# A change to a kernel

A Trainium2 kernel in Tile. Each change is traced through the code before it is run; then its result is given, and at the end why.

## The inputs

From the reference program:

~~~python
D_MODEL = 1024
BATCH = 1
SEQ = 128
DEPTH = 2
DEC_BATCH = 1
DEC_SEQ = 512
PAST_LEN = 128
GRID_W = 64
N_EVEN = (DEPTH + 1) // 2
N_ODD = DEPTH // 2
HEAD_DIM = 64
N_HEADS = 8
N_KV_HEADS = 2
GROUP = N_HEADS // N_KV_HEADS
ATT_WIDTH = N_HEADS * HEAD_DIM
KV_WIDTH = N_KV_HEADS * HEAD_DIM
WINDOW = 128
BLK = 128
ROPE_BASE = 10000.0
CONV_CH = 512
CONV_K = 31
IN_EVEN = ATT_WIDTH + 2 * KV_WIDTH + 2 * CONV_CH
MIX_EVEN = ATT_WIDTH + CONV_CH
LRU_WIDTH = 1024
LRU_BLOCKS = 8
LRU_BW = LRU_WIDTH // LRU_BLOCKS
LRU_CONV_K = 4
LRU_C = 8.0
D_FF = 4 * D_MODEL
EPS = 1e-6
NEG_INF = -1e30
kernel_name = "hybrid_dit_swa_conformer_rglru_step"
~~~

The reference program's inputs, by name, type and shape:

~~~text
x_prompt: float32 [1, 128, 1024]
x_sample: float32 [1, 512, 1024]
c: float32 [1, 1024]
cache_k: float32 [1, 1, 128, 2, 64]
cache_v: float32 [1, 1, 128, 2, 64]
state_lru: float32 [1, 1, 2, 1024]
c_ctx: float32 [1024]
w_mod: float32 [2, 1024, 6144]
b_mod: float32 [2, 6144]
norm_mix: float32 [2, 1024]
norm_ffn: float32 [2, 1024]
w_ff1: float32 [2, 1024, 4096]
w_ff2: float32 [2, 4096, 1024]
att_in: float32 [1, 1024, 1792]
att_out: float32 [1, 1024, 1024]
att_sink: float32 [1, 8]
conv_w: float32 [1, 31, 512]
conv_b: float32 [1, 512]
conv_norm_g: float32 [1, 512]
conv_norm_b: float32 [1, 512]
lru_in: float32 [1, 1024, 2048]
lru_out: float32 [1, 1024, 1024]
lru_conv_w: float32 [1, 4, 1024]
lru_conv_b: float32 [1, 1024]
lru_wa: float32 [1, 2, 8, 128, 128]
lru_ba: float32 [1, 2, 1024]
lru_wx: float32 [1, 2, 8, 128, 128]
lru_bx: float32 [1, 2, 1024]
lru_lam: float32 [1, 2, 1024]
final_norm: float32 [1024]
~~~

## The kernel

This version passes the check below. Parts that the changes do not touch are left out, as marked.

~~~python
from contextlib import ExitStack, contextmanager
from itertools import count
import numpy as np
import concourse.bass as bass
import concourse.tile as tile
from concourse import mybir
from concourse._compat import with_exitstack
F32 = mybir.dt.float32
F32R = mybir.dt.float32r
AF = mybir.ActivationFunctionType
ALU = mybir.AluOpType
PSUM = bass.MemoryType.PSUM
VEC = {}
_o = 0
for _n, _w in [("cond", 16), ("norm_mix", 16), ("norm_ffn", 16), ("final_norm", 8), ("b_mod", 96),
               ("conv_w", 124), ("conv_b", 4), ("cn_g", 4), ("cn_b", 4), ("lconv_w", 32), ("lconv_b", 8),
               ("ba", 16), ("bx", 16), ("lam", 16), ("state", 16), ("sink", 8)]:
    VEC[_n] = (_o, _o + _w)
    _o += _w
NVEC = _o
KSLOT = {0: (0, 3), 1: (0, 4), 2: (1, 5), 3: (2, 5)}
MSLOT = {0: (3, 6), 1: (1, 5), 2: (1, 5), 3: (0, 3)}
SLOT = [0, 1, 3, 4]
SWAP16 = [(i + 16) % 32 for i in range(32)]
XW = 644
def hy(v):
    return v.rearrange("p (h t) -> p h t", h=2)
@with_exitstack
def backbone(ctx, tc, vecs, xT, wmod, w_att, w_ao, w_ff1, w_ff2, w_li, w_lo, w_lg, w_cv, kcT, vc,
             ident_d, mask_d, rope_d, yo, nkT, nvT, nst):
    nc = tc.nc
    const = ctx.enter_context(tc.tile_pool(name="const", bufs=1))
    wp = ctx.enter_context(tc.tile_pool(name="wp", bufs=1))
    hp = ctx.enter_context(tc.tile_pool(name="hp", bufs=1))
    ps = ctx.enter_context(tc.tile_pool(name="ps", bufs=1, space=PSUM, reuse_waits="tile"))
    spare, turn_ = [], count()
    @contextmanager
    def third():
        with tc.tile_pool(name="p3", bufs=1, space=PSUM, reuse_waits="tile") as pool:
            spare.append(pool)
            yield
            spare.pop()
    def P2():
        if spare and next(turn_) % 3 == 2:
            return spare[0].tile([128, 2, 512], F32, name="p3", tag="p3")
        return ps.tile([128, 2, 512], F32, name="p2", tag="p2", bufs=2)
    def P1():
        return ps.tile([128, 512], F32, name="p1", tag="p1", bufs=2)
    def f32(ap):
        return ap.bitcast(F32)
    def sub_lo(out, full, hi):
        nc.vector.tensor_tensor(out, full, f32(hi), op=ALU.subtract)
    vt = const.tile([128, NVEC], F32, name="vt")
    nc.sync.dma_start(vt, vecs)
    def V(name):
        a, b = VEC[name]
        return vt[:, a:b]
    ident = const.tile([128, 128], F32, name="ident")
    ones = const.tile([128, 128], F32, name="ones")
    nc.vector.memset(ones, 1.0)
    x = const.tile([128, 8, 640], F32, name="x")
    R = const.tile([128, 2, 320], F32, name="R")
    more, unit_ = [], count()
    def raw_unit(ap):
        if more and next(unit_) % 4 == 3:
            raw = more[0].tile([128, 1024], F32, name="wraw", tag="wraw")
        else:
            raw = wp.tile([128, 1024], F32, name="wraw", tag="wraw", bufs=3)
        nc.sync.dma_start(raw, ap)
        return raw
    def parts_tile():
        return tuple(wp.tile([128, 1024], F32R, name=n, tag=n, bufs=3) for n in ("whi", "wlo"))
    def split(hi, lo, raw):
        nc.scalar.activation(hi, raw, AF.Copy)
        sub_lo(lo, raw, hi)
    def weights(ap, offset=4000, own=None):
        with tc.high_priority(offset=offset):
            raw = raw_unit(ap)
            hi, lo = parts_tile() if own is None else (own[:, 0], own[:, 1])
            split(hi, lo, raw)
        return hi, lo
    def halved(h, l, n=320, e=640):
        return (h[:, 0:n], h[:, n:e]), (l[:, 0:n], l[:, n:e])
    def mm(o, w, v, start=False, stop=False, **kw):
        nc.tensor.matmul(o, w, v, start=start, stop=stop, **kw)
    def product(p, wh, wl, cols, rhs):
        n = len(cols)
        for i, (c, ((ha, hb), (la, lb))) in enumerate(zip(cols, rhs)):
            s, e = i == 0, i == n - 1
            cs = slice(c * 128, c * 128 + 128)
            a, b = p[:, 0, 0:ha.shape[1]], p[:, 1, 0:hb.shape[1]]
            mm(a, wh[:, cs], ha, start=s)
            mm(a, wh[:, cs], la)
            mm(b, wh[:, cs], hb, start=s)
            mm(b, wh[:, cs], lb)
            mm(a, wl[:, cs], ha, stop=e)
            mm(b, wl[:, cs], hb, stop=e)
    def product_half(o, wh, wl, cols, rhs, h, w=320):
        for i, (c, (vh, vl)) in enumerate(zip(cols, rhs)):
            cs = slice(c * 128, c * 128 + 128)
            mm(o, wh[:, cs], vh[h][:, 0:w], start=i == 0)
            mm(o, wh[:, cs], vl[h][:, 0:w])
            mm(o, wl[:, cs], vh[h][:, 0:w], stop=i == 7)
    PIECE = ((0, 0, 320, 0, 0), (1, 0, 192, 320, 0), (1, 192, 320, 512, 1))
    def add_half(n, h, src, gate):
        for q, a, b, o, s in PIECE:
            if q == h:
                v = x[:, n, o:o + b - a]
                nc.vector.scalar_tensor_tensor(v, src[:, a:b], gate[:, n, s:s + 1], v, op0=ALU.mult, op1=ALU.add)
    def add_gated(n, p, gate):
        for h in range(2):
            add_half(n, h, p[:, h], gate)
    def newton(v, r, t):
        nc.scalar.activation(r, v, AF.Abs_reciprocal_sqrt)
        nc.scalar.activation(t, r, AF.Square)
        nc.vector.scalar_tensor_tensor(t, t, -0.5, v, op0=ALU.mult, op1=ALU.mult)
        nc.vector.scalar_tensor_tensor(r, t, 1.5, r, op0=ALU.add, op1=ALU.mult)
    SEG = ((0, 512), (512, 640))
    NM = 2
    ORDER = "r0 r1 r2 g0 g1 d0 r3 b0 b1 r4 e0 s0 g2 b2 g3 d2 m0 r5 b3 r6 s2 y0 e2 m2 g5 g4 d4 r7 y2 b4 b5 e4 s4 m4 g6 g7 d6 o1 b6 b7 o0 s6 e6 m6 o2 y4 y6 o3"
    FN = 4
    TUNE = W0, WL, F1, F2, F3, CS, L0 = 5, 6, 6, 3, 5, 3, 3
    class Norm:
        def __init__(self, pool, S, shift=None):
            self.pool, self.n, self.S, self.later = pool, 0, S, []
            self.hh = hp.tile([128, 8, 642], F32R, name="hh", tag="hh")
            self.hl = hp.tile([128, 8, 642], F32R, name="hl", tag="hl")
            if shift is not None:
                self.shift(shift)
        def shift(self, v):
            nc.vector.tensor_copy(self.hh[:, :, 640:642], v)
            sub_lo(self.hl[:, :, 640:642], v, self.hh[:, :, 640:642])
        def add(self, kt):
            self.scaled(kt)
            self.square(kt)
        def scaled(self, kt):
            S, hh = self.S, self.hh
            for s, (a, b) in enumerate(SEG):
                h, v = hh[:, kt, a:b], x[:, kt, a:b]
                nc.scalar.activation(h, v, AF.Copy, scale=S[:, kt, s:s + 1])
                nc.vector.scalar_tensor_tensor(self.hl[:, kt, a:b], v, S[:, kt, s:s + 1], f32(h),
                                               op0=ALU.mult, op1=ALU.subtract)
        def square(self, kt):
            sq = self.pool.tile([128, 640], F32, name="sq", tag="t", bufs=4)
            nc.scalar.activation(sq, x[:, kt], AF.Square)
            self.n += 1
            if self.n == 1:
                self.acc = sq
            elif self.n < 8:
                nc.vector.tensor_tensor(self.acc, self.acc, sq, op=ALU.add)
            else:
                self.last = sq
        def finish(self, pool):
            if self.later is None:
                return
            nc.vector.tensor_tensor(self.acc, self.acc, self.last, op=ALU.add)
            v, t = (pool.tile([128, 2, 320], F32, name=n, tag="t", bufs=4) for n in ("nv", "nt"))
            for h in range(2):
                p = P1()
                nc.tensor.matmul(p[:, 0:320], ones, self.acc[:, h * 320:h * 320 + 320], start=True, stop=True)
                nc.vector.tensor_scalar(v[:, h], p[:, 0:320], 1.0 / 1024, 1e-6, op0=ALU.mult, op1=ALU.add)
            newton(v, R, t)
            for f in self.later:
                f()
            self.later = None
        def then(self, f):
            if self.later is None:
                f()
            else:
                self.later.append(f)
        def rhs(self, e=642):
            return [halved(self.hh[:, k], self.hl[:, k], e=e) for k in range(8)]
    class Final:
        def __init__(self, pool):
            self.pool = pool
            self.hh = hp.tile([128, 8, 640], F32, name="hf", tag="hh")
            self.sq = [pool.tile([128, 640], F32, name=f"sq{i}", tag="t", bufs=4) for i in range(2)]
        def add(self, n, t=slice(0, 640)):
            if n in (0, 7):
                nc.scalar.activation(self.sq[n // 7][:, t], x[:, n, t], AF.Square)
            else:
                q = self.pool.tile([128, 640], F32, name="sq", tag="t", bufs=4)
                nc.scalar.activation(q[:, t], x[:, n, t], AF.Square)
                nc.vector.tensor_tensor(self.sq[0][:, t], self.sq[0][:, t], q[:, t], op=ALU.add)
            nc.scalar.activation(self.hh[:, n, t], x[:, n, t], AF.Copy, scale=V("final_norm")[:, n:n + 1])
        def finish(self, h):
            st = P1()
            v, r, t = (const.tile([128, 3], F32, name=f"{n}{h}") for n in "vrt")
            nc.vector.memset(v, 1.0)
            seg = [(w, h * 320 + o) for w, o in ((128, 0), (128, 128), (64, 256))]
            for b, (w, o) in enumerate(seg):
                for i, q in enumerate(self.sq):
                    nc.tensor.matmul(st[0:w, b:b + 1], q[:, o:o + w], ones[:, 0:1], start=(i == 0), stop=(i == 1))
            for w, c in ((128, slice(0, 2)), (64, slice(2, 3))):
                nc.vector.tensor_scalar(v[0:w, c], st[0:w, c], 1.0 / 1024, 1e-6, op0=ALU.mult, op1=ALU.add)
            newton(v, r, t)
            rows = yo.rearrange("b p d -> (b p) d")
            for b, (w, o) in enumerate(seg):
                p = P2()
                for n in range(8):
                    c = n % 4 * 128
                    nc.tensor.transpose(p[0:w, n // 4, c:c + 128], self.hh[:, n, o:o + w], ident)
                y = wp.tile([128, 1024], F32, name="yo", tag="wraw", bufs=3)
                nc.scalar.activation(y[0:w, 0:512], p[0:w, 0], AF.Copy, scale=r[0:w, b:b + 1])
                nc.vector.tensor_scalar(y[0:w, 512:1024], p[0:w, 1], r[0:w, b:b + 1], None, op0=ALU.mult)
                for c in (slice(0, 512), slice(512, 1024)):
                    nc.sync.dma_start(rows[o:o + w, c], y[0:w, c])
    def normed(o, p):
        nc.vector.tensor_tensor(hy(o), p[:, :, 0:320], R, op=ALU.mult)
        bs = const.tile([128, 2], F32, name="bs", tag="bs", bufs=8)
        nc.vector.tensor_copy(bs, p[:, 1, 320:322])
        return bs
    mods = ExitStack()
    mp = mods.enter_context(tc.tile_pool(name="mp", bufs=1))
    base = mp.tile([128, 8, 32], F32, name="base")
    nc.gpsimd.memset(base, 0.0)
    sg = const.tile([128, 8, 2], F32, name="sg")
    cv = V("cond").rearrange("p (k s) -> p k s", s=2)
    nc.scalar.activation(sg, cv, AF.Sigmoid)
    nc.vector.tensor_tensor(base[:, :, 0:2], sg, cv, op=ALU.mult)
    MOD, SC = {}, {}
    def mod_tile(l, g):
        MOD[l, g] = const.tile([128, 16, 2], F32, name=f"mod{l}{g}")
        return P1()
    def mod_mm(p, raw, half, kt):
        for q in range(4):
            nc.tensor.matmul(p[32 * q:32 * q + 32, half * 256:half * 256 + 256], base[:, kt],
                             raw[:, q * 256:q * 256 + 256], start=(kt == 0), stop=(kt == 7))
    def mod_finish(l, g, half, p, pool):
        t = pool.tile([128, 256], F32, name="mt", tag="mt", bufs=1)
        nc.vector.transpose(out=t, in_=p[:, half * 256:half * 256 + 256])
        tv = t.rearrange("p (c j) -> p c j", j=32)
        m = MOD[l, g][:, half * 8:half * 8 + 8]
        o = (l * 3 + g) * 16 + half * 8
        nc.vector.tensor_tensor(m, tv[:, :, 0:2], V("b_mod")[:, o:o + 8, None].to_broadcast([128, 8, 2]), op=ALU.add)
        if (g, half) in ((0, 1), (2, 0)):
            nm = V("norm_mix" if g == 0 else "norm_ffn")[:, l * 8:l * 8 + 8, None].to_broadcast([128, 8, 2])
            s = const.tile([128, 8, 2], F32, name=f"sc{l}{g}")
            nc.vector.scalar_tensor_tensor(s, m, 1.0, nm, op0=ALU.add, op1=ALU.mult)
            SC[l, g] = s
    def mod_gen(l, g, pool):
        p = mod_tile(l, g)
        for half in (1, 0):
            for kt in range(8):
                raw = pool.tile([128, 1024], F32, name="mraw", tag="mraw", bufs=NM)
                nc.sync.dma_start(raw, wmod[l, g, half, kt])
                mod_mm(p, raw, half, kt)
                if kt == 7:
                    mod_finish(l, g, half, p, pool)
                yield
    fill = []
    def filler(n):
        while n and fill:
            try:
                next(fill[0])
                n -= 1
            except StopIteration:
                fill.pop(0)
    att = ExitStack()
    att.enter_context(third())
    ap_ = att.enter_context(tc.tile_pool(name="ap", bufs=1, reuse_waits="tile"))
    inner = att.enter_context(ExitStack())
    bp = inner.enter_context(tc.tile_pool(name="bp", bufs=1, reuse_waits="tile"))
    p0 = mod_tile(0, 0)
    def first_mods(half, ks):
        for kt in ks:
            raw = (bp if kt % 2 else mp).tile([128, 1024], F32, name="mraw", tag="m" if kt % 2 else "mraw", bufs=3 if kt % 2 else NM)
            nc.sync.dma_start(raw, wmod[0, 0, half, kt])
            mod_mm(p0, raw, half, kt)
        if kt == 7:
            mod_finish(0, 0, half, p0, mp)
    first_mods(1, range(W0))
    early = [weights(w_att[0], 0)]
    first_mods(1, range(W0, 8))
    for k in range(0, 8, 2):
        nc.sync.dma_start(x[:, k:k + 2], xT[:, k:k + 2])
    nm = Norm(ap_, SC[0, 0])
    for k in range(8):
        nm.scaled(k)
# ... lines 280 to 282 left out
    mask = bp.tile([128, 768], F32, name="mask")
    rope = bp.tile([128, 2, 512], F32, name="rope")
    kc = ap_.tile([128, 128], F32, name="kc", tag="t", bufs=4)
    vcs = ap_.tile([128, 128], F32, name="vcs", tag="t", bufs=4)
    qh = ap_.tile([128, 4, 640], F32R, name="qh")
    ql = ap_.tile([128, 4, 640], F32R, name="ql")
    kh = bp.tile([128, 768], F32R, name="kh")
    kl = bp.tile([128, 768], F32R, name="kl")
    vv = bp.tile([128, 6, 128], F32, name="vv")
    def keys(o, src):
        w = src.shape[1]
        split(kh[:, o:o + w], kl[:, o:o + w], src)
    rhs = nm.rhs()
    def att_unit(i):
        wh, wl = weights(w_att[i], 0 if i < WL else 4000)
        p = P2()
        product(p, wh, wl, range(8), rhs)
        return p
    def half(i, p, h, w=320):
        product_half(p[:, h, 0:w], *early[i], range(8), rhs, h, w)
    def shift_part(i, p):
        wh, wl = early[i]
        for c, (vh, vl) in enumerate(rhs):
            cs = slice(c * 128, c * 128 + 128)
            o, sh, sl = p[:, 1, 320:322], vh[1][:, 320:322], vl[1][:, 320:322]
            mm(o, wh[:, cs], sh, start=c == 0)
            mm(o, wh[:, cs], sl)
            mm(o, wl[:, cs], sh, stop=c == 7)
    U, Z = [], []
    def lat(t, o=0):
        return t[:, o:o + 512]
    def cxt(t, o):
        return t[:, o:o + 128]
    def conv_gen(j):
        z = Z[j]
        u = U[j]
        wv = V("conv_w")[:, j * 31:j * 31 + 31]
        nc.vector.tensor_scalar(z, u[:, 0:656], wv[:, 0:1], V("conv_b")[:, j:j + 1], op0=ALU.mult, op1=ALU.add)
        yield
        for k in range(1, 31):
            nc.vector.scalar_tensor_tensor(z, u[:, k:k + 656], wv[:, k:k + 1], z, op0=ALU.mult, op1=ALU.add)
            yield
    PE_CONV = (2, 3)
    def conv_mm(j):
        pz = P2()
        for g in range(4):
            w = bp.tile([128, 9, 128], F32, name="cw", tag="cw", bufs=2)
            nc.sync.dma_start(w, w_cv[PE_CONV.index(j), g].rearrange("p (b m) -> p b m", b=9))
            o = pz[:, g // 2, g % 2 * 164:g % 2 * 164 + 164]
            for b in range(9):
                nc.tensor.matmul(o, w[:, b], U[j][:, g, b:b + 164], start=b == 0, stop=b == 8)
                if b % 3 == 2 and b < 8:
                    yield
            zv = Z[j].rearrange("p (n s) -> p s n", s=4)
            for s in range(4):
                nc.scalar.activation(zv[32 * g:32 * g + 32, s], o[32 * s:32 * s + 32], AF.Copy)
            if g == 3:
                nc.scalar.activation(Z[j], Z[j], AF.Identity, bias=V("conv_b")[:, j:j + 1])
            yield
    convs = []
    def conv_step(n):
        while n and convs:
            try:
                next(convs[0])
                n -= 1
            except StopIteration:
                convs.pop(0)
    def conv_in(j):
        pa, pg = [first[i] if i < 3 else att_unit(i) for i in (2 * j, 2 * j + 1)]
        ta = ap_.tile([128, 640], F32, name="ta", tag="t", bufs=4)
        ba = normed(ta, pa)
        sgm = ap_.tile([128, 640], F32, name="sgm", tag="t", bufs=4)
        bg = normed(sgm, pg)
        for q, (a, b) in enumerate(SEG):
            nc.scalar.activation(sgm[:, a:b], sgm[:, a:b], AF.Sigmoid, bias=bg[:, q:q + 1])
        v = [(ta[:, a:b], ba[:, q:q + 1], sgm[:, a:b]) for q, (a, b) in enumerate(SEG)]
        u = ap_.tile([128, 688], F32, name="u", tag="u", bufs=5)
        for a, b in ((0, 15), (527, 542), (670, 688)):
            nc.gpsimd.memset(u[:, a:b], 0.0)
        for o, (x0, b0, g0) in zip((lat(u, 15), cxt(u, 542)), v):
            nc.vector.scalar_tensor_tensor(o, x0, b0, g0, op0=ALU.add, op1=ALU.mult)
        Z.append(ap_.tile([128, 656], F32, name=f"z{j}", tag=f"z{j}"))
        if j not in PE_CONV:
            U.append(u)
            convs.append(conv_gen(j))
        else:
            up = ap_.tile([128, 4, 172], F32, name="up", tag="u", bufs=5)
            uv = u.rearrange("p (n s) -> p s n", s=4)
            for g in range(4):
                for s in range(4):
                    nc.scalar.activation(up[32 * s:32 * s + 32, g], uv[32 * g:32 * g + 32, s], AF.Copy)
            U.append(up)
    def unpack(p):
        t = ap_.tile([128, 640], F32, name="qkv", tag="t", bufs=4)
        bs = normed(t, p)
        for q, (a, b) in enumerate(SEG):
            nc.scalar.activation(t[:, a:b], t[:, a:b], AF.Identity, bias=bs[:, q:q + 1])
        return t
    def rotate(t):
        t1 = bp.tile([128, 512], F32, name="rt1", tag="m", bufs=3)
        nc.vector.stream_shuffle(t1, t[:, 0:512], SWAP16)
        nc.vector.tensor_tensor(t1, t1, rope[:, 1], op=ALU.mult)
        nc.vector.tensor_tensor(t[:, 0:512], t[:, 0:512], rope[:, 0], op=ALU.mult)
        nc.vector.tensor_tensor(t[:, 0:512], t[:, 0:512], t1, op=ALU.add)
    def key():
        t = unpack(att_unit(8))
        nc.sync.dma_start(nkT, t[:, 512:640])
        keys(640, t[:, 512:640])
        rotate(t)
        keys(0, t[:, 0:256])
        keys(384, t[:, 256:512])
    def value():
        t = unpack(att_unit(9))
        nc.sync.dma_start(nvT, t[:, 512:640])
        return t
    def turn(t):
        p = P2()
        for b in range(5):
            nc.tensor.transpose(p[:, b // 4, (b % 4) * 128:(b % 4) * 128 + 128], t[:, b * 128:b * 128 + 128], ident)
        pv = p.rearrange("p k (s d) -> p k s d", d=128)
        for k, i, s0, s1 in ((0, 0, 0, 2), (0, 2, 3, 5), (1, 0, 5, 6)):
            nc.scalar.activation(vv[:, s0:s1], pv[:, k, i:i + s1 - s0], AF.Copy)
    def query(c):
        t = unpack(att_unit(10 + c))
        rotate(t)
        nc.scalar.activation(qh[:, c], t, AF.Copy)
        sub_lo(ql[:, c], t, qh[:, c])
    first = [P2() for _ in range(3)]
    product(first[0], *early[0], range(8), nm.rhs(640))
    half(1, first[1], 0)
    first_mods(0, range(4))
    half(2, first[2], 0)
    nm.finish(ap_)
    first_mods(0, range(4, 8))
    nm.shift(MOD[0, 0][:, 0:8])
    half(1, first[1], 1, 322)
    shift_part(0, first[0])
    half(2, first[2], 1, 322)
    for t, d in ((rope, rope_d), (kc, kcT), (vcs, vc), (ident, ident_d), (mask, mask_d)):
        nc.sync.dma_start(t, d)
    conv_in(0)
    conv_in(1)
    keys(256, kc)
    nc.scalar.activation(vv[:, 2], vcs, AF.Copy)
    key()
    v = value()
    query(0)
    query(1)
    turn(v)
    query(2)
    query(3)
    conv_in(2)
    conv_in(3)
    fill.append(mod_gen(0, 1, mp))
    sink = V("sink")
    S_all = [hp.tile([128, 8, 512], F32, name="S", tag=t) for t in ("hl", "hh")]
    slot = count()
    class Block:
        def __init__(self, n, kv):
            self.n, self.kv, self.S = n, kv, []
            r = self.r = slice(kv * 64, kv * 64 + 64)
            if n < 4:
                (k0, k1), (m0, m1) = KSLOT[n], MSLOT[n]
            else:
                (k0, k1), (m0, m1) = (5, 6), (0, 1)
            self.K = kh[r, k0 * 128:k1 * 128], kl[r, k0 * 128:k1 * 128]
            self.vs = list(range(k0, k1))
            self.N = 128 * (m1 - m0)
            self.mask = mask[:, m0 * 128:m1 * 128]
            self.qs = slice(n * 128, n * 128 + 128)
            self.mx, self.ss, self.es = (None,) * 3
        def reduced(self, g, o):
            if g == 0:
                self.mx, self.ss, self.es = (bp.tile([128, 4], F32, name=n, tag=n, bufs=2) for n in ("mx", "ss", "es"))
            N, i = self.N, next(slot) % 16
            s = S_all[i // 8][:, i % 8]
            nc.vector.tensor_tensor_reduce(out=s[:, :N], in0=o, in1=self.mask, scale=0.125,
                                           scalar=sink[:, self.kv * 4 + g:self.kv * 4 + g + 1],
                                           op0=ALU.add, op1=ALU.max, accum_out=self.mx[:, g:g + 1])
            self.S.append(s)
        def softmax(self):
            N, kv, mx, ss, es, S = self.N, self.kv, self.mx, self.ss, self.es, self.S
            nc.vector.tensor_scalar(mx, mx, -1.0, None, op0=ALU.mult)
            nc.vector.tensor_tensor(es, sink[:, kv * 4:kv * 4 + 4], mx, op=ALU.add)
            for g in range(4):
                nc.scalar.activation(S[g][:, :N], S[g][:, :N], AF.Exp, bias=mx[:, g:g + 1], scale=1.0,
                                     accum_out=ss[:, g:g + 1])
            nc.scalar.activation(es, es, AF.Exp)
            nc.vector.tensor_tensor(ss, ss, es, op=ALU.add)
            nc.vector.reciprocal(ss, ss)
            for g in range(4):
                nc.scalar.activation(S[g][:, :N], S[g][:, :N], AF.Copy, scale=ss[:, g:g + 1])
    def scores(pair, g):
        p = P2()
        for i, (q, k) in enumerate(((qh, 0), (qh, 1), (ql, 0))):
            for b in pair:
                mm(p[:, b.kv, 0:b.N], q[b.r, g, b.qs], b.K[k], start=i == 0, stop=i == 2)
        for b in pair:
            b.reduced(g, p[:, b.kv, 0:b.N])
    def emit_values(n):
        pair = blocks[n]
        pav = P1()
        vs = pair[0].vs
        for j, sl in enumerate(vs):
            th = bp.tile([128, 2, 512], F32, name="th", tag="m", bufs=3)
            pt = P2()
            for b in pair:
                for g in range(4):
                    nc.tensor.transpose(pt[:, b.kv, g * 128:g * 128 + 128], b.S[g][:, j * 128:j * 128 + 128], ident)
            nc.scalar.activation(th, pt, AF.Copy)
            for b in pair:
                c = slice(b.kv * 64, b.kv * 64 + 64)
                nc.tensor.matmul(pav[c], vv[:, sl, c], th[:, b.kv], start=(j == 0), stop=(j == len(vs) - 1))
        pv4 = pav.rearrange("p (g t) -> p g t", g=4)
        qs = pair[0].qs
        nc.scalar.activation(qh[:, :, qs], pv4, AF.Copy)
        sub_lo(ql[:, :, qs], pv4, qh[:, :, qs])
    cm = []
    def layer_norm():
        zs = ((0, 512), (527, 655))
        zb = lambda b: 527 if b == 4 else b * 128
        def total(t):
            acc = ap_.tile([128, 656], F32, name="zsum", tag="u", bufs=5)
            nc.vector.tensor_tensor(acc, t[0], t[1], op=ALU.add)
            for v in t[2:]:
                nc.vector.tensor_tensor(acc, acc, v, op=ALU.add)
            return acc
        acc = total(Z)
        yield
        pm = P2()
        pm = pm[:, 0], pm[:, 1]
        for p, (a, b) in zip(pm, zs):
            nc.tensor.matmul(p[:, 0:b - a], ones, acc[:, a:b], start=True, stop=True)
        SQ = []
        for j in range(4):
            for p, (a, b) in zip(pm, zs):
                nc.vector.scalar_tensor_tensor(Z[j][:, a:b], p[:, 0:b - a], -1.0 / 512, Z[j][:, a:b],
                                               op0=ALU.mult, op1=ALU.add)
            sq = ap_.tile([128, 656], F32, name="zsq", tag="u", bufs=5)
            nc.scalar.activation(sq, Z[j], AF.Square)
            SQ.append(sq)
            if j:
                nc.vector.tensor_tensor(SQ[0], SQ[0], sq, op=ALU.add)
        yield
        pv = P2()
        pv = pv[:, 0], pv[:, 1]
        v = ap_.tile([128, 640], F32, name="lv", tag="t", bufs=4)
        r = ap_.tile([128, 640], F32, name="lr", tag="t", bufs=4)
        t = ap_.tile([128, 640], F32, name="lt", tag="t", bufs=4)
        for p, (a, b), o in zip(pv, zs, (0, 512)):
            nc.tensor.matmul(p[:, 0:b - a], ones, SQ[0][:, a:b], start=True, stop=True)
            nc.vector.tensor_scalar(v[:, o:o + b - a], p[:, 0:b - a], 1.0 / 512, 1e-6, op0=ALU.mult, op1=ALU.add)
        newton(v, r, t)
        yield
        for j in range(4):
            s32 = ap_.tile([128, 640], F32, name="s32", tag="t", bufs=4)
            for o, (a, b), (c0, c1) in zip((0, 512), zs, SEG):
                zv = Z[j][:, a:b]
                nc.vector.tensor_tensor(zv, zv, r[:, o:o + b - a], op=ALU.mult)
                nc.scalar.activation(s32[:, c0:c1], zv, AF.Silu,
                                     bias=V("cn_b")[:, j:j + 1], scale=V("cn_g")[:, j:j + 1])
            mh = ap_.tile([128, 640], F32R, name="mh", tag="u", bufs=5)
            ml = ap_.tile([128, 640], F32R, name="ml", tag=f"z{j}")
            nc.scalar.activation(mh, s32, AF.Copy)
            sub_lo(ml, s32, mh)
            cm.append(halved(mh, ml))
    blocks = [[Block(n, kv) for kv in range(2)] for n in (4, 0, 1, 2, 3)]
    def out_proj(w, i, rhs, add):
        wh, wl = weights(w[i])
        for h in range(2):
            p = P2()
            product(p, wh, wl, [2 * k + h for k in range(4)], rhs)
            add(2 * (i % 4) + h, p)
    qr = [halved(qh[:, g], ql[:, g]) for g in range(4)]
    ln = layer_norm()
    fill.extend(conv_mm(j) for j in PE_CONV)
    fill.append(mod_gen(0, 2, mp))
    filler(F1)
    for i, pair in enumerate(blocks):
        for g in range(4):
            scores(pair, g)
            if g % 2:
                filler(F2)
        if i:
            emit_values(i - 1)
        for b in pair:
            b.softmax()
        if i == CS:
            conv_step(200)
        filler(F3)
        if i >= L0:
            next(ln, None)
    conv_step(200)
    emit_values(4)
    filler(100)
    for _ in ln:
        pass
    G = MOD[0, 1][:, 0:8]
    for t in range(4):
        out_proj(w_ao, t, qr, lambda n, p: add_gated(n, p, G))
    nm = Norm(ap_, SC[0, 2], MOD[0, 1][:, 8:16])
    def add_norm(n, p):
        add_gated(n, p, G)
        nm.add(n)
# ... lines 587 to 589 left out
    COMBO = {"11": 0, "22": 1, "21": 2, "T1": 3, "T2": 4, "T4": 5, "T3": 6, "12": 7}
    def mlp(l, pre, gate, pool, nfill, nxt, banks):
        rhs = pre.rhs()
        more.append(pool)
        U_ = [banks.tile([128, 512], F32, name=f"bu{i}") for i in range(2)]
        def relu(r, p):
            bs = normed(r, p)
            for q, (a, b) in enumerate(SEG):
                nc.scalar.activation(r[:, a:b], r[:, a:b], AF.Relu, bias=bs[:, q:q + 1])
        def hidden_pair(r0, r1, all_):
            for r in (r0, r1):
                nc.scalar.activation(r, r, AF.Square)
            n = 8 if all_ else 7
            fh, fl = (pool.tile([128, n, 320], F32R, name=t, tag=t, bufs=4) for t in ("fh", "fl"))
            T = pool.tile([128, 4, 320], F32, name="T", tag="T")
# ... lines 605 to 617 left out
        def up(g, f):
            wh, wl = weights(w_ff1[l, g * 8 + f])
            p = P2()
            product(p, wh, wl, range(8), rhs)
            if (g, f) == (0, 0):
                for u in U_:
                    mm(u[:, 0:320], wh[:, 0:128], rhs[0][0][0], start=True, stop=True)
            pre.finish(pool)
            return p
        def hidden(g, f, p):
            r = held[f % 2] = pool.tile([128, 640], F32, name="fr", tag="t", bufs=4)
            pre.then(lambda: relu(r, p))
            if f % 2:
                r0 = held[0]
                pre.then(lambda: hid.update({f // 2: hidden_pair(r0, r, l == 1 and g == 3)}))
            filler(nfill)
        def both(g, f):
            hidden(g, f, up(g, f))
        def blocks_of(g, pairs):
            raw, k, t = {}, count(), []
            def ready(v):
                i = next(k) % 2
                if i == 0:
                    t[:] = parts_tile()
                o = slice(i * 512, i * 512 + 512)
                split(t[0][:, o], t[1][:, o], v)
                return t[0][:, o], t[1][:, o]
            def block(j, name):
                with tc.high_priority(offset=4000):
                    if name == "A11":
                        raw[j] = [raw_unit(w_ff2[l, g * 8 + 2 * j + i]) for i in range(2)]
                    X, Y = raw[j]
                    x0, x1, y0, y1 = X[:, 0:512], X[:, 512:1024], Y[:, 0:512], Y[:, 512:1024]
# ... lines 651 to 659 left out
        def down(g, pairs, between, done):
            block = blocks_of(g, pairs)
            def times(o, j, w, c, ks=range(4), start=True, wb=None):
                wh, wl = wb or block(j, w)
                for i in ks:
                    fh, fl = hid[i]
                    cs = slice(i * 128, i * 128 + 128)
                    vh, vl = fh[:, COMBO[c]], fl[:, COMBO[c]]
                    mm(o, wh[:, cs], vh, start=start and i == 0, skip_group_check=True)
                    mm(o, wh[:, cs], vl, skip_group_check=True)
                    mm(o, wl[:, cs], vh, stop=i == 3, skip_group_check=True)
                return wh, wl
            late = []
            def pair(j):
# ... lines 674 to 676 left out
                if j == 0:
                    w1, w5 = times(a, j, "A11", "11", range(3)), times(f, j, "S1", "T1", range(3))
                    times(a, j, "", "11", [3], wb=w1)
                    times(f, j, "", "T1", [3], wb=w5)
                else:
                    times(a, j, "A11", "11")
                    times(f, j, "S1", "T1")
                nc.scalar.activation(u, a, AF.Copy)
                add_half(n1, 0, f, gate)
                while late:
                    late.pop(0)()
                    filler(nfill)
                    break
                times(a, j, "A12", "21", start=False)
                add_half(n0, 1, a, gate)
                times(u, j, "S2", "T2", start=False)
                add_half(n0, 0, u, gate)
                while late:
                    late.pop(0)()
                    filler(nfill)
                times(f, j, "S4", "22", start=False)
                add_half(n0, 0, f, gate)
                done(n0)
                def third_():
                    times(u, j, "S3", "T3", start=False)
                    add_half(n1, 0, u, gate)
                def fourth():
                    times(u, j, "A22", "T4", start=False)
                    add_half(n1, 1, u, gate)
                    done(n1)
                late.extend((third_, fourth))
            for j in pairs:
                pair(j)
# ... lines 710 to 712 left out
        begun = {}
        both(0, 0)
        for g in range(4):
            for f in range(1, 8):
                if (g, f) not in begun:
                    both(g, f)
            done = lambda n: None
            if g < 3:
                both(g + 1, 0)
            else:
                nrm = nxt()
                done = nrm.add
            def between(g=g):
                if g < 3:
                    begun[g + 1, 1] = up(g + 1, 1)
            down(g, range(2 if g == 3 and l == 1 else 4), between, done)
            for (a, f), p in list(begun.items())[g:]:
                hidden(a, f, p)
        if l == 1:
            own = hp.tile([128, 2, 1024], F32R, name="wown", tag="hl")
            ws = [weights(w_ff2[1, 28 + i], own=own if i == 3 else None) for i in range(4)]
            order = [0, 2, 4, 6, 1, 3, 5, 7]
            names = (("12", "11"), ("22", "21"))
            rest = [tuple(tuple(t[:, COMBO[names[f % 2][h]]] for h in range(2)) for t in hid[f // 2]) for f in order]
            for h in range(2):
                for n in range(4, 8):
                    p = P1()
                    product_half(p[:, 0:320], *ws[n - 4], range(8), rest, h)
                    add_half(n, h, p, gate)
                    nrm.add(n, slice(h * 320, h * 320 + 320))
                    if h == 1 and n == FN:
                        nrm.finish(0)
            nrm.finish(1)
        more.pop()
        return nrm
    with ExitStack() as ff:
        pool = ff.enter_context(tc.tile_pool(name="ff0", bufs=1, reuse_waits="tile"))
        banks = ff.enter_context(tc.tile_pool(name="pb0", bufs=1, space=PSUM, reuse_waits="tile"))
        for g in range(3):
            fill.append(mod_gen(1, g, mp))
        nm = mlp(0, nm, MOD[0, 2][:, 8:16], pool, 1,
                 lambda: Norm(pool, SC[1, 0], MOD[1, 0][:, 0:8]), banks)
    mods.close()
    lru = ExitStack()
    lru.enter_context(third())
    lp = lru.enter_context(tc.tile_pool(name="lp", bufs=1, reuse_waits="tile"))
    sp = const.tile([128, 16], F32, name="sp")
    sp2 = const.tile([128, 16], F32, name="sp2")
    z2 = const.tile([128, 16], F32, name="z2")
    pl = const.tile([128, 16], F32, name="pl")
    lam = V("lam")
    nc.vector.tensor_scalar(pl, lam, -1.0, None, op0=ALU.mult)
    nc.vector.tensor_tensor(sp, pl, lam, op=ALU.min)
    nc.scalar.activation(sp, sp, AF.Sigmoid)
# ... lines 767 to 770 left out
    poly = const.tile([128, 16], F32, name="poly")
    nc.vector.tensor_scalar(poly, z2, 1.0 / 19, 1.0 / 17, op0=ALU.mult, op1=ALU.add)
    for k in range(7, -1, -1):
        nc.vector.tensor_tensor(poly, poly, z2, op=ALU.mult)
        nc.vector.tensor_scalar(poly, poly, 1.0 / (2 * k + 1), None, op0=ALU.add)
    nc.vector.scalar_tensor_tensor(sp, poly, 2.0, sp, op0=ALU.mult, op1=ALU.mult)
    nc.vector.scalar_tensor_tensor(sp, pl, 0.0, sp, op0=ALU.max, op1=ALU.add)
    nc.vector.tensor_scalar(sp2, sp, 2.0, None, op0=ALU.mult)
    nc.vector.tensor_scalar(sp, sp, -4.0, None, op0=ALU.mult)
    hb = const.tile([128, 32], F32, name="hb")
    nc.vector.tensor_scalar(hb[:, 0:16], V("ba"), 0.5, None, op0=ALU.mult)
    nc.vector.tensor_scalar(hb[:, 16:32], V("bx"), 0.5, None, op0=ALU.mult)
    nst_t = const.tile([128, 16], F32, name="nst_t")
    rhs = nm.rhs()
    T = {}
    def lt(name, bufs, w=XW, dt=F32):
        return lp.tile([128, w], dt, name=name, tag=name, bufs=bufs)
    def rec(j):
        wh, wl = weights(w_li[(j // 4) * 8 + j % 4])
        p = P2()
        product(p, wh, wl, range(8), rhs)
        nm.finish(lp)
        nm.then(lambda: conv4(j, p))
    def conv4(j, p):
        t = lp.tile([128, 640], F32, name="rt", tag="t", bufs=4)
        bs = normed(t, p)
        rp = lt("rp", 2, 648)
        for a, b in ((0, 1), (513, 515), (643, 648)):
            nc.gpsimd.memset(rp[:, a:b], 0.0)
        for q, (o, (a, b)) in enumerate(zip((lat(rp, 1), cxt(rp, 515)), SEG)):
            nc.scalar.activation(o, t[:, a:b], AF.Identity, bias=bs[:, q:q + 1])
        xc = lt("xc", 5)
        wv = V("lconv_w")[:, j * 4:j * 4 + 4]
        nc.scalar.activation(xc, rp[:, 0:XW], AF.Identity, scale=wv[:, 0:1], bias=V("lconv_b")[:, j:j + 1])
        for k in range(1, 4):
            nc.vector.scalar_tensor_tensor(xc, rp[:, k:k + XW], wv[:, k:k + 1], xc, op0=ALU.mult, op1=ALU.add)
        xh = lt("xh", 2, dt=F32R)
        nc.scalar.activation(xh, xc, AF.Copy)
        xl = lt("xl", 2, dt=F32R)
        sub_lo(xl, xc, xh)
        T[j] = dict(xc=xc, xh=xh, xl=xl)
    GW = {}
    def gates(j):
        if j // 2 not in GW:
            GW[j // 2] = weights(w_lg[j // 2])
        wh, wl = GW[j // 2]
        d = T[j]
        pr_ = [halved(d["xh"], d["xl"], 322, XW)]
        for dr in range(2):
            for w, n in enumerate(("ra", "ib")):
# ... lines 821 to 823 left out
                c = w * 16 + dr * 8 + j
                nc.scalar.activation(hy(t), p[:, :, 0:322], AF.Tanh, bias=hb[:, c:c + 1], scale=0.5)
                d[n, dr] = t
    def gate_br(j):
        wh, wl = weights(w_li[(j // 4) * 8 + 4 + j % 4])
        p = P2()
        product(p, wh, wl, range(8), rhs)
        g = lt("gt", 4, 640)
        T[j]["gb"] = normed(g, p)
        T[j]["g"] = g
    def decay(js):
        t4 = lp.tile([128, 4, XW], F32, name="t4", tag="t4")
        for k, (j, dr) in enumerate((j, dr) for j in js for dr in range(2)):
            d = T[j]
            c = slice(dr * 8 + j, dr * 8 + j + 1)
            r, i = d["ra", dr], d["ib", dr]
            nc.scalar.activation(t4[:, k], r, AF.Tanh, scale=sp2[:, c], bias=sp2[:, c])
            nc.scalar.activation(r, r, AF.Exp, scale=sp[:, c], bias=sp[:, c])
            nc.vector.scalar_tensor_tensor(i, i, 1.0, d["xc"], op0=ALU.add, op1=ALU.mult)
        return t4
    def scans(js, t4):
        nc.scalar.activation(t4, t4, AF.Sqrt, scale=0.25)
        for q, j in enumerate(js):
            d = T[j]
            for dr in range(2):
# ... lines 849 to 852 left out
                for lo_, hi_, init in ((0, 512, h0), (514, 642, 0.0)):
                    if dr == 0:
                        v = slice(lo_, hi_)
                    else:
                        v = slice(hi_ - 1, lo_ - 1 if lo_ else None, -1)
                    nc.vector.tensor_tensor_scan(i[:, v], a[:, v], i[:, v], init, op0=ALU.mult, op1=ALU.add)
# ... lines 859 to 861 left out
            hs = lp.tile([128, 640], F32, name="hs", tag="t", bufs=4)
# ... lines 863 to 865 left out
    def gelu(js):
        for j in js:
            g = T[j]["g"]
            for q, (a, b) in enumerate(SEG):
                nc.scalar.activation(g[:, a:b], g[:, a:b], AF.Gelu_apprx_tanh, bias=T[j]["gb"][:, q:q + 1])
    def merge(js):
        for j in js:
            g = T[j]["g"]
            nc.vector.tensor_tensor(g, g, T[j]["hs"], op=ALU.mult)
    def halves(js):
        for j in js:
            g = T[j]["g"]
            yh, yl = Yf(j)
            nc.scalar.activation(yh, g, AF.Copy)
            sub_lo(yl, g, yh)
    Y0 = [(lp.tile([128, 640], F32R, name=f"yh{j}"), lp.tile([128, 640], F32R, name=f"yl{j}")) for j in range(4)]
    Y1 = []
    def Yf(j):
        if j < 4:
            return Y0[j]
        Y1.append((lp.tile([128, 640], F32R, name="y1h", tag="ra", bufs=5),
                   lp.tile([128, 640], F32R, name="y1l", tag="ib", bufs=5)))
        return Y1[-1]
    G = MOD[1, 1][:, 0:8]
# ... lines 890 to 898 left out
    def add_norm(n, p):
        add_gated(n, p, G)
        nm.add(n)
# ... lines 902 to 904 left out
    with ExitStack() as ff:
        pool = ff.enter_context(tc.tile_pool(name="ff1", bufs=1, reuse_waits="tile"))
        banks = ff.enter_context(tc.tile_pool(name="pb1", bufs=1, space=PSUM, reuse_waits="tile"))
        mlp(1, nm, MOD[1, 2][:, 8:16], pool, 0, lambda: Final(pool), banks)
def _cols(v, n):
    return v.reshape(n, 128).T
def _units(w, order=range(8)):
    k, n = w.shape
    return w.reshape(k // 1024, 8, 128, n // 128, 128)[:, list(order)].transpose(0, 3, 2, 1, 4).reshape(-1, 128, 1024)
def _halves(w):
    return w.reshape(2, 4, 128, 4, 2, 128).transpose(0, 3, 2, 1, 4, 5).reshape(8, 128, 1024)
def _taps(w, tiles):
    o = np.zeros((len(tiles), 4, 4, 32, 9, 4, 32), np.float32)
    c = np.arange(32)
    for i, t in enumerate(tiles):
        for g in range(4):
            for s in range(4):
                for b in range(9):
                    for j in range(4):
                        if 0 <= 4 * b + s - j < 31:
                            o[i, g, s, c, b, j, c] = w[4 * b + s - j, t * 128 + g * 32:t * 128 + g * 32 + 32]
    return o.reshape(len(tiles), 4, 128, 1152)
# ... lines 927 to 942 left out
def _layout(i):
    D = 1024
# ... lines 945 to 959 left out
    wmod = i["w_mod"].reshape(2, 8, 128, 3, 2, 8, 4, 32).transpose(0, 3, 4, 1, 2, 6, 5, 7).reshape(2, 3, 2, 8, 128, 1024)
# ... lines 961 to 978 left out
    w_cv = _taps(i["conv_w"][0], (2, 3))
# ... lines 980 to 984 left out
_OUTS = [("y", (5, 128, 1024)), ("nkT", (128, 128)), ("nvT", (128, 128)), ("nst", (128, 16))]
def kernel(**inputs):
# ... lines 987 to 992 left out
    for name, a in arrs.items():
        a = np.ascontiguousarray(a)
        arrays["in_" + name] = a
        args.append(nc.dram_tensor("in_" + name, a.shape, mybir.dt.from_np(a.dtype), kind="ExternalInput").ap())
    for name, shape in _OUTS:
        args.append(nc.dram_tensor("out_" + name, shape, F32, kind="ExternalOutput").ap())
# ... lines 999 to 1008 left out
~~~

## The check

Each version is built for the chip and then run in the instruction-level simulator with its race detector on. The run must end, and the outputs must be finite and agree with the reference within bounds. A version can fail by a data race, a semaphore race, a deadlock, NaN or inf, wrong values, a read of memory that it has not written, or a refusal by the build. The simulator fills memory that was never written with NaN and refuses most reads of bytes that still belong to an earlier tile. Tile gives a tile its slot at its first write; tiles of one tag take their slots in the order in which the code first writes them, while other ready work may be reordered; a deadlock over slots is found when the kernel is built.

## Change 1, to the kernel above

~~~diff
--- before.py
+++ after.py
@@ -119,7 +119,7 @@
     NM = 2
     ORDER = "r0 r1 r2 g0 g1 d0 r3 b0 b1 r4 e0 s0 g2 b2 g3 d2 m0 r5 b3 r6 s2 y0 e2 m2 g5 g4 d4 r7 y2 b4 b5 e4 s4 m4 g6 g7 d6 o1 b6 b7 o0 s6 e6 m6 o2 y4 y6 o3"
     FN = 4
-    TUNE = W0, WL, F1, F2, F3, CS, L0 = 5, 6, 6, 3, 5, 3, 3
+    TUNE = W0, WL, F1, F2, F3, CS, L0 = 5, 6, 6, 3, 5, 3, 4
     class Norm:
         def __init__(self, pool, S, shift=None):
             self.pool, self.n, self.S, self.later = pool, 0, S, []
@@ -238,15 +238,16 @@
             s = const.tile([128, 8, 2], F32, name=f"sc{l}{g}")
             nc.vector.scalar_tensor_tensor(s, m, 1.0, nm, op0=ALU.add, op1=ALU.mult)
             SC[l, g] = s
-    def mod_gen(l, g, pool):
+    def mod_gen(l, g, pool=None):
         p = mod_tile(l, g)
         for half in (1, 0):
             for kt in range(8):
-                raw = pool.tile([128, 1024], F32, name="mraw", tag="mraw", bufs=NM)
-                nc.sync.dma_start(raw, wmod[l, g, half, kt])
+                own = pool is not None and kt % 2
+                raw = (pool if own else mp).tile([128, 1024], F32, name="mraw", tag="mr" if own else "mraw", bufs=2)
+                nc.gpsimd.dma_start(raw, wmod[l, g, half, kt])
                 mod_mm(p, raw, half, kt)
                 if kt == 7:
-                    mod_finish(l, g, half, p, pool)
+                    mod_finish(l, g, half, p, mp)
                 yield
     fill = []
     def filler(n):
@@ -264,7 +265,7 @@
     p0 = mod_tile(0, 0)
     def first_mods(half, ks):
         for kt in ks:
-            raw = (bp if kt % 2 else mp).tile([128, 1024], F32, name="mraw", tag="m" if kt % 2 else "mraw", bufs=3 if kt % 2 else NM)
+            raw = (bp if kt % 2 else mp).tile([128, 1024], F32, name="mraw", tag="m" if kt % 2 else "mraw", bufs=2)
             nc.sync.dma_start(raw, wmod[0, 0, half, kt])
             mod_mm(p0, raw, half, kt)
         if kt == 7:
@@ -326,16 +327,18 @@
     def conv_mm(j):
         pz = P2()
         for g in range(4):
-            w = bp.tile([128, 9, 128], F32, name="cw", tag="cw", bufs=2)
-            nc.sync.dma_start(w, w_cv[PE_CONV.index(j), g].rearrange("p (b m) -> p b m", b=9))
+            wd = w_cv[PE_CONV.index(j), g].rearrange("p (b m) -> p b m", b=9)
             o = pz[:, g // 2, g % 2 * 164:g % 2 * 164 + 164]
             for b in range(9):
-                nc.tensor.matmul(o, w[:, b], U[j][:, g, b:b + 164], start=b == 0, stop=b == 8)
+                if b % 3 == 0:
+                    w = bp.tile([128, 3, 128], F32, name="cw", tag="cw", bufs=4)
+                    nc.sync.dma_start(w, wd[:, b:b + 3])
+                nc.tensor.matmul(o, w[:, b % 3], U[j][:, g, b:b + 164], start=b == 0, stop=b == 8)
                 if b % 3 == 2 and b < 8:
                     yield
             zv = Z[j].rearrange("p (n s) -> p s n", s=4)
             for s in range(4):
-                nc.scalar.activation(zv[32 * g:32 * g + 32, s], o[32 * s:32 * s + 32], AF.Copy)
+                nc.vector.tensor_copy(zv[32 * g:32 * g + 32, s], o[32 * s:32 * s + 32])
             if g == 3:
                 nc.scalar.activation(Z[j], Z[j], AF.Identity, bias=V("conv_b")[:, j:j + 1])
             yield
@@ -379,7 +382,7 @@
             nc.scalar.activation(t[:, a:b], t[:, a:b], AF.Identity, bias=bs[:, q:q + 1])
         return t
     def rotate(t):
-        t1 = bp.tile([128, 512], F32, name="rt1", tag="m", bufs=3)
+        t1 = bp.tile([128, 512], F32, name="rt1", tag="m", bufs=2)
         nc.vector.stream_shuffle(t1, t[:, 0:512], SWAP16)
         nc.vector.tensor_tensor(t1, t1, rope[:, 1], op=ALU.mult)
         nc.vector.tensor_tensor(t[:, 0:512], t[:, 0:512], rope[:, 0], op=ALU.mult)
@@ -433,7 +436,6 @@
     query(3)
     conv_in(2)
     conv_in(3)
-    fill.append(mod_gen(0, 1, mp))
     sink = V("sink")
     S_all = [hp.tile([128, 8, 512], F32, name="S", tag=t) for t in ("hl", "hh")]
     slot = count()
@@ -471,7 +473,7 @@
             nc.vector.tensor_tensor(ss, ss, es, op=ALU.add)
             nc.vector.reciprocal(ss, ss)
             for g in range(4):
-                nc.scalar.activation(S[g][:, :N], S[g][:, :N], AF.Copy, scale=ss[:, g:g + 1])
+                nc.vector.tensor_scalar(S[g][:, :N], S[g][:, :N], ss[:, g:g + 1], None, op0=ALU.mult)
     def scores(pair, g):
         p = P2()
         for i, (q, k) in enumerate(((qh, 0), (qh, 1), (ql, 0))):
@@ -484,7 +486,7 @@
         pav = P1()
         vs = pair[0].vs
         for j, sl in enumerate(vs):
-            th = bp.tile([128, 2, 512], F32, name="th", tag="m", bufs=3)
+            th = bp.tile([128, 2, 512], F32, name="th", tag="m", bufs=2)
             pt = P2()
             for b in pair:
                 for g in range(4):
@@ -493,6 +495,7 @@
             for b in pair:
                 c = slice(b.kv * 64, b.kv * 64 + 64)
                 nc.tensor.matmul(pav[c], vv[:, sl, c], th[:, b.kv], start=(j == 0), stop=(j == len(vs) - 1))
+            filler(1)
         pv4 = pav.rearrange("p (g t) -> p g t", g=4)
         qs = pair[0].qs
         nc.scalar.activation(qh[:, :, qs], pv4, AF.Copy)
@@ -555,21 +558,30 @@
             add(2 * (i % 4) + h, p)
     qr = [halved(qh[:, g], ql[:, g]) for g in range(4)]
     ln = layer_norm()
-    fill.extend(conv_mm(j) for j in PE_CONV)
-    fill.append(mod_gen(0, 2, mp))
-    filler(F1)
+    def turns(*gens):
+        gens = list(gens)
+        while gens:
+            for g in list(gens):
+                try:
+                    next(g)
+                    yield
+                except StopIteration:
+                    gens.remove(g)
+    def both(*gens):
+        for g in gens:
+            yield from g
+    fill.append(turns(both(mod_gen(0, 1, bp), mod_gen(0, 2, bp)), both(*(conv_mm(j) for j in PE_CONV))))
+    filler(4)
     for i, pair in enumerate(blocks):
         for g in range(4):
             scores(pair, g)
-            if g % 2:
-                filler(F2)
+            filler(2)
         if i:
             emit_values(i - 1)
         for b in pair:
             b.softmax()
         if i == CS:
             conv_step(200)
-        filler(F3)
         if i >= L0:
             next(ln, None)
     conv_step(200)
@@ -749,7 +761,7 @@
         pool = ff.enter_context(tc.tile_pool(name="ff0", bufs=1, reuse_waits="tile"))
         banks = ff.enter_context(tc.tile_pool(name="pb0", bufs=1, space=PSUM, reuse_waits="tile"))
         for g in range(3):
-            fill.append(mod_gen(1, g, mp))
+            fill.append(mod_gen(1, g))
         nm = mlp(0, nm, MOD[0, 2][:, 8:16], pool, 1,
                  lambda: Norm(pool, SC[1, 0], MOD[1, 0][:, 0:8]), banks)
     mods.close()
~~~

### Trace

1. Hunks in order.
   - `L0` goes 3 to 4.
   - `mod_gen` takes odd units from `pool` under tag `mr` (bufs 2), or all from `mp` when `pool` is None. Its loads are issued from GpSimd, and `mt` comes from `mp`.
   - `first_mods`: tag `m` drops from 3 slots to 2; `mraw` stays at 2.
   - `conv_mm`: `cw` becomes four tiles of three taps. The PSUM-to-`Z` copies move from ScalarE to VectorE.
   - `rotate` and `th`: `m` with bufs 2.
   - The early `fill.append(mod_gen(0, 1, mp))` is gone.
   - `softmax` scales with VectorE `tensor_scalar`.
   - `emit_values` gains `filler(1)` per key slot.
   - `turns` and `both` are new. `filler(4)` replaces `filler(F1)`, each score gets `filler(2)`, and `filler(F3)` is gone.
   - Layer 1 modulation calls `mod_gen(1, g)`.

2. SBUF at the attention peak, bytes per partition.
   - const: vt 1600, ident and ones 1024, x 20480, R 2560, six MOD 768, four SC 256, sg 64, bs 256 if padded to 32 bytes, and later small tiles about 700, giving about 27700.
   - wp: 9 x 4096 = 36864.
   - hp: 2 x 20544 = 41088.
   - mp: 1024 + 8192 + 1024 = 10240.
   - ap: t 10240, qh and ql 20480, u 5 x 2752 = 13760, z 4 x 2624 = 10496, giving 54976.
   - bp: mask 3072, rope 4096, kh and kl 6144, vv 3072, m 8192, cw 4 x 1536 = 6144, mr 8192, mx/ss/es about 192, giving 39104.
   - The sum is about 209980. The usable space is about 208 KiB, as the Trainium skill's SBUF page gives it, so about 2.8 KB remain. Growth against the old kernel is 8192 - 4096 - 3072 = 1024. Left-out const tiles could take some of the gap, but the visible small ones are at most 128 bytes each. It fits on the printed lines.

3. Are `Z[2]` and `Z[3]` complete in trace order before `total(Z)` reads them? One `conv_mm` yields at b=2, b=5 and the end of each g: 3 x 4 = 12 units, 24 for both. The two modulations give 32. `turns` alternates with modulation first, so conv units are calls 2, 4, ..., 48. Calls before the first `next(ln, None)`, which now comes at i=4: `filler(4)` gives 4, scores give 5 x 4 x 2 = 40, and `emit_values(0..3)` give 1 + 3 + 4 + 4 = 12 from the key slots of each block. The total is 56, and conv ended at 48. At i=3 the count would be 44, which explains `L0 = 4`. `Z[0]` and `Z[1]` come from `conv_step(200)` at i=3, where 62 yields finish both generators. Ordered correctly.

4. Do the `bp` tiles of `mod_gen` outlive `bp`? All 56 units are used at call 56, and `filler(100)` follows `emit_values(4)`. The reads of `MOD[0, 1]` and `SC[0, 2]` follow that drain too. The lines that close `inner` are left out, but no generator is still live.

5. PSUM pair slots: a `pz` held over many units would matter most in `p3`, which has one slot. Counting `P2()` calls: `first` takes 0-2, att_unit(3) 3, key 4, value 5, two queries 6-7, turn 8, two queries 9-10, conv_in(2) 11-12, conv_in(3) 13-14. Call 2 of `filler(4)` opens the first `pz` as 15; 15 % 3 = 0, so it is in `p2`. i=0 scores are 16-19 (calls 12). i=1 scores are 20-23 (calls 20). emit_values(0) uses 24 (call 21). i=2 scores 25, 26 and 27 reach calls 23, 25 and 27. Call 26 opens the second `pz` as 28; 28 % 3 = 1, again `p2`. One `p2` slot and `p3` remain for scores and `pt`, each of which is drained by its own reader before the next filler is traced. No cycle.

6. `P1` has two slots. A modulation holds one for 16 units and `pav` holds the other across the new `filler(1)`. Inside that filler `mod_gen(0, 2)` may start. Its first write comes after `mod_finish` has read mod(0,1)'s tile, and that read needs nothing of `pav`. Only one modulation is open, since `both` chains them. No circular wait.

7. Could an open accumulation be broken by the interleaving? `pav`, the modulation tile and `pz` lie in different banks. Inside `pz`, g=1 begins in the bank of g=0 only after g=0 ended at b=8, so clearing bits there loses no partial sum. Modulation half 1 is likewise finished before half 0 starts in its bank.

8. `cw`: at b = 0, 3, 6 a new tile is loaded from `wd[:, b:b + 3]`, shape [128, 3, 128], then read as `w[:, b % 3]` for b, b+1, b+2. The last trip loads 6:9 and reads indices 0, 1, 2. Each byte is written before it is read. A generator keeps at most one live tile across a yield, so four slots cannot lock.

9. `m` with two slots: `first_mods` takes odd kt 1, 3, 5, 7, each freed by its own matmuls. `rt1` is done within `rotate`. `th` j is consumed by the `pav` matmuls before `th` j+1 is traced. No reader needs three at once.

10. New VectorE copy: `o[32 * s:32 * s + 32]` is PSUM fp32 [32, 164], and `zv[32 * g:..., s]` is SBUF fp32 with 656 / 4 = 164 elements. There is one PSUM input and starts are multiples of 32. Does a differing input and output quadrant hang? The skill's VectorE page ties the hang to two SBUF tensor inputs in different quadrants; this has none, and a change of start quadrant only holds the instruction. TensorE's next write to the bank is ordered by the bank tracker. The later `Identity` activation reads `Z[j]` whole, after g=3's copies, across engines with a tracked dependency.

11. `tensor_scalar` in `softmax`: `S[g][:, :N]` is rewritten in place with identical patterns, so no partial overlap exists. `ss[:, g:g + 1]` is an fp32 [128, 1] pointer, written by `reciprocal` just before on the same engine; Tile places that wait. The value equals the former `Copy` with scale.

12. GpSimd loads: source and destination are both fp32 [128, 1024] with 4 KiB rows, 128 in number, without cast. A slot moving from a sync load to a GpSimd load is released by the `mod_mm` reads, not by queue order. `base` is memset once on GpSimd long before.

13. Names: `mlp` defines its own `both(g, f)`, so the outer one is hidden there. `own` is local to `mod_gen`; with `pool=None` it is False and `mp` is used, open until `mods.close()`. `F1`, `F2`, `F3` and `NM` are merely unused. The `u` slots: u0, u1, up2 and up3 leave a fifth for `zsum`, and at i=4 their readers are already traced.

14. Weighing: no printed line yields a certain fault. The riskiest new access is `total(Z)` reading conv results at i=4, closed by 56 calls against 48 needed. Next is the 2.8 KB space margin, then the long-held `pz`, which lands in `p2` both times. Forecast: the version builds and agrees with the reference.

Verdict before the run: it passes the check (chance of passing: 86 in 100).

### Result

The version passed the check. It also gave the right result on a Trainium2 chip.

## Why change 1 passed

A near version read memory that it had not written, or went out of bounds:

~~~text
RuntimeError: Attempt to read data for sbuf tensor z3_1253 (id: 137) accessed memory that's partially uninitialized
~~~

From that version to this one:

~~~diff
--- before.py
+++ after.py
@@ -120,5 +120,5 @@
     ORDER = "r0 r1 r2 g0 g1 d0 r3 b0 b1 r4 e0 s0 g2 b2 g3 d2 m0 r5 b3 r6 s2 y0 e2 m2 g5 g4 d4 r7 y2 b4 b5 e4 s4 m4 g6 g7 d6 o1 b6 b7 o0 s6 e6 m6 o2 y4 y6 o3"
     FN = 4
-    TUNE = W0, WL, F1, F2, F3, CS, L0 = 5, 6, 6, 3, 5, 3, 3
+    TUNE = W0, WL, F1, F2, F3, CS, L0 = 5, 6, 6, 3, 5, 3, 4
     class Norm:
         def __init__(self, pool, S, shift=None):
@@ -339,5 +339,5 @@
             zv = Z[j].rearrange("p (n s) -> p s n", s=4)
             for s in range(4):
-                nc.scalar.activation(zv[32 * g:32 * g + 32, s], o[32 * s:32 * s + 32], AF.Copy)
+                nc.vector.tensor_copy(zv[32 * g:32 * g + 32, s], o[32 * s:32 * s + 32])
             if g == 3:
                 nc.scalar.activation(Z[j], Z[j], AF.Identity, bias=V("conv_b")[:, j:j + 1])
~~~

The easiest place to break is the order in which `layer_norm` reads `Z` and the fillers write it. `total(Z)` runs at the first `next(ln, None)`. `Z[3]` gets its last quadrant only in the final unit of the second `conv_mm`.

`turns` alternates modulation and convolution, modulation first. Each `conv_mm` has 4 x 3 = 12 units, so the 24 convolution units fall on calls 2, 4, ..., 48.

At the end of trip i=3 the calls are 4 + 4 x 8 + (1 + 3 + 4) = 44. That is 22 convolution units: `Z[3]` has its copies for g = 0, 1, 2, but partitions 96 to 127 are unwritten. At the end of i=4 they are 4 + 40 + 12 = 56, past 48. `L0` set to 4 keeps the read after the writes.

The near version had 3 there, and its message names `z3_1253` as "partially uninitialized", which fits the missing quadrant. The message does not name the reader; likely it is the add in `total`. The move of the copies from `nc.scalar.activation` to `nc.vector.tensor_copy` changes no trace position, so it does not bear on the message.

The rule comes from the code and the check: a read traced before its write has no write to depend on, and here the read of never-written memory is refused.

The trace in hindsight. The forecast was right, and step 3 decided it: 44 calls at i=3, 48 needed, 56 at i=4.

One side claim is false. Step 6 says "Inside that filler `mod_gen(0, 2)` may start". `mod_gen(0, 1)` takes odd calls 1 to 31, so `mod_gen(0, 2)` starts at call 33. `emit_values(1)` holds calls 30 to 32, so call 33 is the first filler after a score at i=3, with no `pav` being filled in the trace.

The space sum in step 2 recounts to about 209980 bytes of about 212800. It left unprinted const tiles open, and the passing build settles that it fits. The pass also settles the doubts over the P2 and P1 slots. The chip run gave the right result.

To carry over. When units are interleaved through a counted filler, count the calls made before the first consumer is traced and compare them with the position of the last write that it needs. A start index such as `L0` must be recounted whenever the order or number of filler calls changes.
